# A change to a kernel

A Trainium2 kernel in Tile. Each change is traced through the code before it is run; then its result is given, and at the end why.

## The inputs

From the reference program:

~~~python
D_MODEL = 1024
BATCH = 1
SEQ = 256
DEPTH = 1
POOL_WIDTH = D_MODEL // 2
POOL_WINDOWS = (2, 4, 8, 16)
POOL_GROUPS = len(POOL_WINDOWS)
POOL_GC = POOL_WIDTH // POOL_GROUPS
HEAD_DIM = 64
ATTN_HEADS = (D_MODEL // 2) // HEAD_DIM
ATTN_WIDTH = ATTN_HEADS * HEAD_DIM
MOBA_BLOCK = 256
MOBA_TOPK = 3
QUERY_CHUNK = 64
ROPE_THETA = 500000.0
ROT_DIM = HEAD_DIM // 4
N_BRANCH = 2
IN_WIDTH = 2 * POOL_WIDTH + 4 * ATTN_WIDTH + N_BRANCH * D_MODEL
EPS = 1e-6
DEPTH_2 = 2
CHUNK = 64
Q_BLOCK = 128
N_HEADS_SB = 8
N_HEADS_DIFF = 4
N_HEADS_CHUNK = D_MODEL // HEAD_DIM
D_SB = N_HEADS_SB * HEAD_DIM
D_DIFF = N_HEADS_DIFF * 2 * HEAD_DIM
D_MIX = D_SB + D_DIFF
D_IN_EVEN = 3 * D_SB + 3 * D_DIFF
ROT_DIM_2 = HEAD_DIM // 4
LEFT_CHUNKS = 8
BAND = (LEFT_CHUNKS + 1) * CHUNK
REL_CLIP = 128
N_REL = 2 * REL_CLIP + 1
D_FF_DENSE = 2816
N_EXPERTS = 8
TOP_K = 2
D_FF_EXPERT = 3584
RMS_EPS = 1e-6
N_EVEN = (DEPTH_2 + 1) // 2
N_ODD = DEPTH_2 // 2
F32 = jnp.float32
DEPTH_3 = 2
def setup_inputs(seed=0):
    out = dict(first_inputs(seed))
    for name, value in second_inputs(seed + 1).items():
        if name != "x":
            out[name + "_2"] = value
    for name, value in third_inputs(seed + 2).items():
        if name != "x":
            out[name + "_3"] = value
    return out
def setup_inputs(seed=0):
    import zlib
    import numpy as np
    out = dict(_drawn_inputs(seed))
    spreads = {}
    factors = {'b_ada': 2.69,
     'ev_q_norm_2': 3.016,
     'od_attn_norm_2': 2.671,
     'od_q_norm_2': 3.609,
     'od_k_norm_2': 3.009,
     'nsa_pe_k_3': 64.0,
     'nsa_pe_v_3': 4.875,
     'norm_g_3': 3.029,
     'nsa_w_ck1_3': 4.294,
     'nsa_w_ck2_3': 4.076}
    for name, (base, spread) in spreads.items():
        noise = np.random.default_rng([zlib.crc32(name.encode()), seed]).standard_normal(out[name].shape)
        drawn = base * np.exp(spread * noise) if base else spread * noise
        out[name] = jnp.asarray(drawn.astype(out[name].dtype))
    for name, factor in factors.items():
        out[name] = (out[name] * factor).astype(out[name].dtype)
    return out
~~~

## The kernel

This version passes the check below. Parts that the changes do not touch are left out, as marked.

~~~python
import math
from collections import deque
from contextlib import ExitStack
import numpy as np
import concourse.bass as bass
import concourse.tile as tile
from concourse import mybir
F32 = mybir.dt.float32
F32R = mybir.dt.float32r
BF16 = mybir.dt.bfloat16
I32 = mybir.dt.int32
AF = mybir.ActivationFunctionType
ALU = mybir.AluOpType
AX = mybir.AxisListType.X
D = 1024
S = 256
EPS = 1e-6
N_RAW = 7
N_HL = 4
NEG = -1e30
ROWS = [("c", 8), ("b_ada", 24), ("g_final", 8), ("g_norm", 8), ("pool_scale", 4), ("ev_attn_norm_2", 8), ("ev_ffn_norm_2", 8),
        ("od_attn_norm_2", 8), ("od_ffn_norm_2", 8), ("norm_g_3", 16), ("od_q", 1), ("od_k", 1)]
VECS = ["ev_q_norm_2", "ev_k_norm_2", "ev_lambda_q1_2", "ev_lambda_k1_2", "ev_lambda_q2_2", "ev_lambda_k2_2", "ev_subln_2"]
N_ROWS = sum(n for _, n in ROWS)
def rope_cols(pos):
    inv = np.float32(500000.0) ** (-np.arange(0, 16, 2, dtype=np.float32) / np.float32(16))
    ang = pos.astype(np.float32)[:, None] * inv.astype(np.float32)[None, :]
    c, s = np.cos(ang).astype(np.float32), np.sin(ang).astype(np.float32)
    return np.concatenate([c, c], 1), np.concatenate([-s, s], 1)
def shape_constants():
    i = np.arange(128)
    p, f = i[:, None], i[None, :]
    neg = np.float32(NEG)
    z = np.float32(0)
    cst = [
        (p == f).astype(np.float32),
        np.where(p < f, z, neg),
        np.zeros((128, 128), np.float32),
        np.where(f <= p, z, -neg),
        np.zeros((128, 128), np.float32),
        np.where((p < 64) & (f >= 64), -neg, z),
        (p < f).astype(np.float32),
        -(p >= f).astype(np.float32),
        (p <= f).astype(np.float32),
        np.broadcast_to(f, (128, 128)).astype(np.float32),
    ]
    inv = (np.float32(500000.0) ** (-np.arange(0, 16, 2, dtype=np.float32) / np.float32(16))).astype(np.float32)
    cst.append(np.broadcast_to(np.tile(inv, 2)[None], (128, 16)))
    cst = np.ascontiguousarray(np.concatenate(cst, 1), dtype=np.float32)
    band = np.zeros((4, 256, 256), np.float32)
    t = np.arange(256)
    for g, w in enumerate((2, 4, 8, 16)):
        cnt = np.minimum(t + 1, w).astype(np.float32)
        inside = (t[:, None] <= t[None, :]) & (t[:, None] > t[None, :] - w)
        band[g] = np.where(inside, np.float32(1) / cnt[None, :], z) - np.eye(256, dtype=np.float32)
    b0 = band[:, :128, :].transpose(1, 0, 2).reshape(128, 1024)
    b1 = band[:, 128:, 128:].transpose(1, 0, 2).reshape(128, 512)
    band = np.ascontiguousarray(np.concatenate([b0, b1], 1))
    co, si = rope_cols(t)
    rope = np.stack([co, si], 1).reshape(2, 128, 2, 16).transpose(1, 0, 2, 3)
    cend = (i % 32) * 16 + 31
    cc, cs = rope_cols(cend)
    ropec = np.stack([cc, cs], 1)
    c32 = np.arange(32)
    valid = ((c32[None, :] * 16 + 31 <= t[:, None]) & (c32[None, :] < 15)).reshape(2, 128, 32).transpose(1, 0, 2)
    addm = np.where(valid, z, -neg)
    addm[:, :, 15:] = -2 * neg
    rope = np.concatenate([rope.reshape(128, 64), ropec.reshape(128, 32), valid.astype(np.float32).reshape(128, 64),
                           addm.reshape(128, 64)], 1)
    rope = np.ascontiguousarray(rope, dtype=np.float32)
    sel = np.zeros((128, 4, 128), np.float32)
    for g in range(4):
        for r in range(4):
            for c in range(32):
                sel[32 * g + c, g, 32 * r + c] = 1
    return {"cst": cst, "band": band, "rope": rope, "sel4": sel}
class K:
    def __init__(s, ctx, tc, A):
        s.tc, s.nc, s.A = tc, tc.nc, A
        nc = s.nc
        s.cp = ctx.enter_context(tc.tile_pool(name="consts", bufs=1))
        s.ring = ctx.enter_context(tc.tile_pool(name="ring", bufs=1))
        s.st = ctx.enter_context(tc.tile_pool(name="state", bufs=1))
        s.psp = ctx.enter_context(tc.tile_pool(name="psum", bufs=1, space=bass.MemoryType.PSUM))
        nc.scalar.preload_act_table_set("exp_and_others")
        s.nx = 0
        s.ahead = {}
# ... lines 88 to 93 stand in the diff
        v = lambda i: cst[:, i * 128:(i + 1) * 128]
        s.ident, s.strict, s.negtri, s.utri, s.iota = v(0), v(6), v(7), v(8), v(9)
        s.m_causal, s.m_chunk = cst[:, 256:512], cst[:, 512:768]
        rows = s.st.tile([128, 256], F32, tag="sq", name="rows", bufs=2)[:, 0:128]
        nc.sync.dma_start(out=rows[0:N_ROWS, :], in_=A["rows"])
        nc.scalar.dma_start(out=s.ident, in_=A["cst"][:, 0:128])
        s.ones = s.cp.tile([128, 128], F32, name="ones")
        nc.vector.memset(s.ones, 1.0)
        s.negones = s.cp.tile([128, 128], F32, name="negones")
        nc.vector.memset(s.negones, -1.0)
        p = s.ps("tp")
        nc.tensor.transpose(p[:, :N_ROWS], rows[:N_ROWS, :], s.ident[:N_ROWS, :N_ROWS])
        s.cs = s.cp.tile([128, 8, 2], F32R, name="cs")
        nc.vector.tensor_copy(s.cs[:, :, 0], p[:, :8])
        nc.vector.tensor_tensor(out=s.cs[:, :, 1], in0=p[:, :8], in1=s.cs[:, :, 0].bitcast(F32), op=ALU.subtract)
        cols = s.cp.tile([128, N_ROWS], F32, name="cols")
        nc.vector.tensor_copy(cols, p[:, :N_ROWS])
        s.col = {}
        r = 0
        for n, k in ROWS:
            s.col[n] = cols[:, r:r + k]
            r += k
        s.cst = cst
    def more_constants(s):
        nc = s.nc
        nc.sync.dma_start(out=s.cst[:, 128:], in_=s.A["cst"][:, 128:])
        cb = s.cp.tile([128, 4, 128], BF16, name="cb")
        nc.vector.tensor_copy(cb[:, 0:2], s.cst[:, :256].rearrange("p (a b) -> p a b", b=128))
        nc.vector.tensor_copy(cb[:, 2], s.strict)
        nc.vector.tensor_copy(cb[:, 3], s.ones)
        s.idb, s.m_strict, s.before, s.onesb = (cb[:, i] for i in range(4))
    def load_x(s):
        s.x0 = s.newx()
        x0 = s.A["x"].rearrange("a (t p) d -> p (a t) d", p=128)
        for t in range(2):
            s.nc.sync.dma_start(out=s.x0[:, t], in_=x0[:, t])
        return s.x0
    def ps(s, tag):
        return s.psp.tile([128, 512], F32, tag=tag, name="ps_" + tag, bufs={"mm": 4, "dn": 2, "tp": 2}[tag])
    def mm(s, out, lhsT, rhs, start=True, stop=True):
        s.nc.tensor.matmul(out, lhsT, rhs, start=start, stop=stop, skip_group_check=True)
    def newx(s):
        return s.st.tile([128, 2, D], F32, tag="x", name="x", bufs=2)
    def row(s, pool, ap, n, tag, bufs=1):
        t = pool.tile([128, n], F32, tag=tag, name=tag, bufs=bufs)
        s.nc.gpsimd.dma_start(out=t, in_=ap.partition_broadcast(128))
        return t
    def rsqrt(s, pool, a, n, scale, tag, pool_engine=False):
        v = s.nc.vector
        w = pool.tile([128, 4, n], F32, tag=tag, name=tag, bufs=2)
        b, y, q, h = (w[:, i] for i in range(4))
        v.tensor_scalar(b, a, scale, EPS, op0=ALU.mult, op1=ALU.add)
        v.tensor_scalar(y.bitcast(I32), b.bitcast(I32), 1, None, op0=ALU.arith_shift_right)
        v.tensor_scalar(y.bitcast(I32), y.bitcast(I32), -1, 0x5f3759df, op0=ALU.mult, op1=ALU.add)
        if pool_engine:
            v = s.nc.gpsimd
        v.tensor_scalar(h, b, -0.5, None, op0=ALU.mult)
        for _ in range(3):
            v.tensor_tensor(out=q, in0=y, in1=y, op=ALU.mult)
            v.tensor_tensor(out=q, in0=q, in1=h, op=ALU.mult)
            if pool_engine:
                v.tensor_scalar(q, q, 1.5, None, op0=ALU.add)
                v.tensor_tensor(out=y, in0=q, in1=y, op=ALU.mult)
# ... lines 157 to 173 stand in the diff
        out = []
# ... lines 175 to 188 stand in the diff
    def tok_src(s, W, kc, ch, c, w):
        return W[kc * 128:(kc + ch) * 128, c:c + w].rearrange("(k p) n -> p k n", p=128)
    def proj_tok(s, *a, **k):
        for _ in s.proj_tok_g(*a, **k):
            pass
    def proj_feat(s, *a, **k):
        for _ in s.proj_feat_g(*a, **k):
            pass
    def behind(s, *gens):
        s.bg.extend(gens)
    def fill(s, n):
        s.due += n
        while s.due >= 1 and s.bg:
            s.due -= 1
            if next(s.bg[0], s) is s:
                s.bg.popleft()
        if not s.bg:
            s.due = 0
    def flush(s):
        while s.bg:
            s.fill(1)
    def proj_tok_g(s, a, W, c0, n, evac, nt=2, after=None, tail=False):
        ah, al = a
        KC = W.shape[0] // 128
        for c in range(0, n, 512):
            w = min(512, n - c)
            ps = [s.ps("mm") for _ in range(nt)]
            last = tail and c + 512 >= n and KC <= 4
            got, n_ = [], 0
            for kc in range(0, KC, 4):
                ch = min(4, KC - kc)
                got += [(kc + k0, hi, lo) for k0, hi, lo in s.wload(s.tok_src(W, kc, ch, c0 + c, w), ch, w)]
                if last and kc + ch < KC:
                    continue
                for ts in ([(t,) for t in range(nt)] if last else [range(nt)]):
                    for k0, hi, lo in got:
                        ks = range(hi.shape[1])
                        for i, (x, y) in enumerate(((ah, hi), (al, hi), (ah, lo))):
                            for k in ks:
                                for t in ts:
                                    s.mm(ps[t][:, :w], x[:, k0 + k, t * 128:(t + 1) * 128], y[:, k],
                                         start=(k0 == 0 and i == 0 and k == 0),
                                         stop=(k0 + k == KC - 1 and i == 2))
                            n_ += len(ks)
                            if n_ % 4 == 0 and (k0 + k < KC - 1 or i < 2):
                                yield
                    if last:
                        evac(c, w, ts[0], ps[ts[0]][:, :w])
                        yield
                got = []
            if not last:
                for t in range(nt):
                    evac(c, w, t, ps[t][:, :w])
            if after is not None:
                after(c // 128, (c + w) // 128)
            yield
    def proj_feat_g(s, a, W, c0, n, evac):
        ah, al = a
        KC = W.shape[0] // 128
        w = 2048 // KC // 256 * 256
        f = 0
        for c in range(0, n, w):
            for b, hi, lo in s.wload(W[:, c0 + c:c0 + c + w].rearrange("(k p) n -> p k n", p=128), KC, w, by_col=True):
                for o in range(0, hi.shape[2], 128):
                    if f == 0:
                        ps = s.ps("mm").rearrange("p (f t) -> p f t", f=2)
                    for i, (x, y) in enumerate(((ah, hi), (al, hi), (ah, lo))):
# ... lines 256 to 262 left out
    def split(s, hi, lo, src):
        s.nc.scalar.activation(hi, src, AF.Copy)
        s.nc.vector.tensor_tensor(out=lo, in0=src, in1=hi.bitcast(F32), op=ALU.subtract)
    def hl(s, pool, shape, tag, bufs=1):
        tags = tag if isinstance(tag, list) else [tag + "h", tag + "l"]
        return [pool.tile(shape, F32R, tag=e, name=e, bufs=bufs) for e in tags]
    def to_T(s, pool, src, KC, tag, cols=None, shift=None, bufs=1):
        nc = s.nc
        h, l = s.hl(pool, [128, KC, 256], tag, bufs)
        for k in range(0, KC, 2):
            p = s.ps("tp").rearrange("p (f t) -> p f t", f=2)
            for f in range(2):
                for t in range(2):
                    nc.tensor.transpose(p[:, f, t * 128:(t + 1) * 128], src[:, t, (k + f) * 128:(k + f + 1) * 128],
                                        s.ident)
            if cols is None:
                s.split(h[:, k:k + 2], l[:, k:k + 2], p)
                continue
            for f in range(2):
                g = cols[:, k + f:k + f + 1]
                o = h[:, k + f]
                if shift is None:
# ... lines 285 to 293 left out
    def squares(s, x, ss, cols):
        for t in range(2):
            for i, (a, b) in enumerate(cols):
                q = s.st.tile([128, 512], BF16, tag="sq", name="sq", bufs=2)
                s.nc.scalar.activation(q[:, :b - a], x[:, t, a:b], AF.Square, accum_out=ss[:, t, a // 512:a // 512 + 1])
    def rstd(s, ss, pool_engine=False):
        t = s.st.tile([128, 2], F32, tag="ssum", name="ssum", bufs=2)
        s.nc.vector.tensor_tensor(out=t, in0=ss[:, :, 0], in1=ss[:, :, 1], op=ALU.add)
        return s.rsqrt(s.st, t, 2, 1.0 / D, "rs2", pool_engine)
# ... lines 303 to 310 left out
    def fill_T(s, h, x, k0, k1, cols=None, at=0):
        nc = s.nc
        for k in range(k0, k1, 2):
# ... lines 314 to 318 left out
            if cols is None:
# ... lines 320 to 347 left out
    def pairs_T(s, pool, src, n, tag, scale=None):
        o = pool.tile([128, n, 256], F32, tag=tag, name=tag)
        for k in range(0, n, 2):
            p = s.ps("tp").rearrange("p (f t) -> p f t", f=2)
            for f in range(2):
                for t in range(2):
                    s.nc.tensor.transpose(p[:, f, t * 128:(t + 1) * 128], src[:, t, (k + f) * 128:(k + f + 1) * 128],
                                          s.ident)
            if scale is not None:
# ... lines 357 to 360 left out
    def softmax(s, pool, q, k, sums, bias, negated=True, extra=()):
# ... lines 362 to 371 left out
        for t, (a, b) in enumerate(cut):
# ... lines 373 to 377 left out
        for t, (a, b) in enumerate(cut):
# ... lines 379 to 396 left out
    def qk_softmax_pv(s, pl, q, k, v, sums, bias, O, cc, negated=True, extra=()):
# ... lines 398 to 400 left out
    def scaled(s, out, O, ri):
        n = ri.shape[-1]
        s.nc.vector.tensor_tensor(out=out.rearrange("p (h d) -> p h d", h=n), in0=O.rearrange("p (h d) -> p h d", h=n),
                                  in1=ri[:, :, None].to_broadcast([128, n, O.shape[-1] // n]), op=ALU.mult)
    def causal(s):
        return s.m_causal[:, 128:256], s.m_causal
    def block1(s, x, _h, _close):
        nc, A = s.nc, s.A
        with s.tc.tile_pool(name="b1", bufs=1) as pl:
            Wada = A["w_ada"].rearrange("a k n -> (a k) n")
            def mod_rows(c):
                p = s.ps("mm")
                for i in range(2):
                    for k0, hi, lo in s.wload(s.tok_src(Wada, 4 * i, 4, c, 512), 4, 512):
                        for j, y in enumerate((hi, lo)):
                            for k in range(hi.shape[1]):
# ... lines 417 to 426 left out
            for half in range(2):
# ... lines 428 to 433 left out
                if half == 0:
# ... lines 435 to 438 left out
                    xn = pl.tile([128, 2, D], F32, tag="sq", name="xn")
                    nc.vector.tensor_scalar(xn[:, 0], x[:, 0], r[:, 0:1], None, op0=ALU.mult)
                    nc.scalar.activation(xn[:, 1], x[:, 1], AF.Copy, scale=r[:, 1:2])
            for half in range(2):
                with s.tc.high_priority():
                    pc = pcs[half]
                    hs = slice(half * 4, half * 4 + 4)
                    for j in range(2):
                        o = slice(j * 8 + half * 4, j * 8 + half * 4 + 4)
                        nc.vector.tensor_tensor(out=mod[:, o], in0=pc[:, 4 * j:4 * j + 4], in1=s.col["b_ada"][:, o], op=ALU.add)
                    nc.vector.scalar_tensor_tensor(out=G[:, hs], in0=mod[:, 8 + half * 4:12 + half * 4], scalar=1.0,
                                                   in1=s.col["g_norm"][:, hs], op0=ALU.add, op1=ALU.mult)
# ... lines 451 to 481 left out
            O = [s.ps("mm") for _ in range(2)]
# ... lines 483 to 509 left out
            nc.vector.tensor_scalar(psc, s.col["pool_scale"], 0.5, None, op0=ALU.mult)
# ... lines 511 to 528 left out
            gate = s.row(pl, A["b_ada"][0, 2048:3072], D, "v")
# ... lines 530 to 549 left out
            s.proj_feat(yp, A["w_pool_up"].rearrange("a k n -> (a k) n"), 0, D, ev_up(0))
            s.proj_feat(ya, A["w_attn_up"].rearrange("a k n -> (a k) n"), 0, D, ev_up2)
            gf = pl.tile([128, 8], F32, name="gf")
            nc.vector.tensor_tensor(out=gf, in0=s.col["g_final"], in1=s.col["ev_attn_norm_2"], op=ALU.mult)
            gr = s.row(pl, A["g_final"], D, "mb")
            xo = s.newx()
# ... lines 556 to 560 left out
            s.proj_tok(mg, A["w_out"].rearrange("a k n -> (a k) n"), 0, D, ev_out, after=blk, tail=True)
            r0 = cl()
            x1 = s.newx()
            ss1 = s.st.tile([128, 2, 2], F32, tag="ss", name="ss", bufs=2)
            for t in range(2):
                nc.vector.scalar_tensor_tensor(out=x1[:, t], in0=xo[:, t], scalar=r0[:, t:t + 1], in1=gr, op0=ALU.mult,
                                               op1=ALU.mult)
            s.squares(x1, ss1, [(0, 512), (512, 1024)])
            def close():
                r1 = s.rstd(ss1)
                r = s.st.tile([128, 2], F32, name="r01")
                nc.vector.tensor_tensor(out=r, in0=r0, in1=r1, op=ALU.mult)
# ... lines 573 to 577 left out
    def final_norm(s, pl, x, ss, g, tag="grow", bufs=1):
        gr = s.row(pl, g, D, tag, bufs)
        r = s.rstd(ss)
        xo = s.newx()
# ... lines 582 to 597 left out
    def sincos(s):
        nc, A = s.nc, s.A
        with s.tc.tile_pool(name="trig", bufs=1) as pl:
# ... lines 601 to 616 left out
            for bits in (8, 8, 8, 24):
                if bits < 24:
                    e = 2.0 ** (bits - 1 - math.floor(math.log2(rest)))
                    part = math.floor(rest * e) / e
                else:
                    part = float(np.float32(rest))
                rest -= part
                nc.vector.scalar_tensor_tensor(out=a, in0=k, scalar=-part, in1=a, op0=ALU.mult, op1=ALU.add)
# ... lines 625 to 633 left out
    def even_mixer(s, x, h, close):
        nc, A = s.nc, s.A
        s.nP = 4
        with s.tc.tile_pool(name="ev", bufs=1) as pl:
# ... lines 638 to 641 left out
            W = A["ev_w_in_2"].rearrange("a k n -> (a k) n")
# ... lines 643 to 647 left out
            s.proj_tok(h, W, 1536, 1536, ev_qkv)
# ... lines 649 to 673 left out
            def stick_qk(b):
                return s.proj_feat_g(h, W, b * 128, 256, lambda i, p: ev_qk(b + i, p))
            s.behind(s.proj_tok_g(h, W, 1024, 512, lambda c, w, t, p: nc.scalar.activation(
# ... lines 677 to 685 left out
            O = [s.ps("mm") for _ in range(2)]
            def stick(pi):
                po = s.ps("mm")
                for o in (0, 64):
# ... lines 690 to 706 left out
                    w = pl.tile([128, 512], F32, tag="th", name="W", bufs=2)[:, :384]
# ... lines 708 to 712 left out
            def diff(n):
# ... lines 714 to 722 left out
                for t, (a, b) in enumerate(((0, 128), (128, 384))):
# ... lines 724 to 748 left out
            xo = s.newx()
# ... lines 750 to 752 left out
            s.behind(s.proj_tok_g(odf, Wo[512:1024], 0, D, s.residual(x, xo)))
# ... lines 754 to 757 left out
            nh, blk, cl = s.open_norm(s.col["ev_ffn_norm_2"], xo)
            s.proj_tok(osb, Wo[0:512], 0, D, s.residual(xo, xo), after=blk, tail=True)
            return xo, nh, cl
    def dense_ffn(s, x, h, close):
        nc, A = s.nc, s.A
        with s.tc.tile_pool(name="ffn", bufs=1) as pl:
            R = s.row_of(pl, close(), "R")
            Rb = R[:, None, :].to_broadcast([128, 2, 256])
            Wg, Wu, Wd = (A[n].rearrange("a k n -> (a k) n") for n in ("ev_w_gate_2", "ev_w_up_2", "ev_w_down_2"))
            act = s.hl(pl, [128, 22, 256], "act")
            for c in range(0, 22, 2):
# ... lines 769 to 772 left out
                s.proj_feat(h, Wg, c * 128, 256, ev_gate)
# ... lines 774 to 777 left out
                s.proj_feat(h, Wu, c * 128, 256, ev_up)
            xo = s.newx()
            nh, blk, cl = s.open_norm(s.col["od_attn_norm_2"], xo)
            s.proj_tok(act, Wd, 0, D, s.residual(x, xo), after=blk)
            return xo, nh, cl
    def odd_mixer(s, x, h, close):
        nc, A = s.nc, s.A
        with s.tc.tile_pool(name="od", bufs=1) as pl:
            r = close()
            W = A["od_w_qkv_2"].rearrange("a k n -> (a k) n")
# ... lines 788 to 790 left out
            nc.vector.scalar_tensor_tensor(out=gk, in0=s.col["od_q"], scalar=0.125, in1=s.col["od_k"], op0=ALU.mult,
                                           op1=ALU.mult)
            on = pl.tile([128, 2, D], F32, name="on")
            sums = pl.tile([128, 2, 16], F32, name="sums")
            ri = pl.tile([128, 2, 16], F32, name="ri")
            def qk_g(qk, half):
                ev = lambda i: lambda c, w, t, p: nc.scalar.activation(qk[:, t, i], p, AF.Copy, scale=r[:, t:t + 1])
                return [s.proj_tok_g(h, W, i * D + half * 512, 512, ev(i)) for i in range(2)]
            def v_of(half):
                v = pl.tile([128, 2, 512], F32, tag="v", name="v", bufs=2)
                s.proj_tok(h, W, 2 * D + half * 512, 512,
                           lambda c, w, t, p: nc.scalar.activation(v[:, t], p, AF.Copy, scale=r[:, t:t + 1]))
                return v
            def biases(half):
                bias = pl.tile([128, 8, 256], F32, tag="bias", name="bias")
                nc.gpsimd.dma_start(out=bias, in_=bass.AP(tensor=F.tensor, offset=F.offset + half * 8 * 383,
# ... lines 807 to 810 left out
                O = [s.ps("mm") for _ in range(2)]
# ... lines 812 to 824 left out
            xo = s.newx()
# ... lines 826 to 848 left out
            T, after, cl = s.open_moe(pl, xo)
            s.proj_tok(oT, Wo[512:1024], 0, D, s.residual(xo, xo), after=after, tail=True)
            return xo, T, cl
    def open_moe(s, pl, xo):
        nc, A = s.nc, s.A
        gr = s.row(pl, A["od_ffn_norm_2"][0], D, "grow")
        rt = pl.tile([128, 8, 8], F32, name="rt")
        nc.gpsimd.dma_start(out=rt, in_=A["od_router_2"][0].rearrange("(k p) n -> p k n", p=128))
        T = s.hl(s.st, [128, 2, D], "h")
        ss = s.st.tile([128, 2, 2], F32, tag="ss", name="ss", bufs=2)
        pr = s.ps("dn")
        def after(k0, k1):
            cs = slice(k0 * 128, k1 * 128)
            xn = pl.tile([128, 2, 512], F32, tag="v", name="xn", bufs=2)
            for t in range(2):
                nc.vector.tensor_tensor(out=xn[:, t], in0=xo[:, t, cs], in1=gr[:, cs], op=ALU.mult)
                s.split(T[0][:, t, cs], T[1][:, t, cs], xn[:, t])
# ... lines 866 to 879 left out
        return T, after, lambda: (s.rstd(ss), pr)
    def fox(s, x, h, close):
        nc, A = s.nc, s.A
        with s.tc.tile_pool(name="fx", bufs=1) as pl:
# ... lines 884 to 888 left out
            W = A["fox_w_in_3"].rearrange("a k n -> (a k) n")
# ... lines 890 to 894 left out
            def gates():
                p = s.few(pl, h, W[:, 3072:3088], 16)
# ... lines 897 to 912 left out
                for i in range(3):
                    nc.vector.tensor_copy(oh[32 * i:32 * i + 16, :], s.ident[0:16, 0:16])
                    part = pl.tile([16, 256], BF16, tag="part", name="part", bufs=2)
                    nc.vector.tensor_copy(part, nct)
                    nc.vector.tensor_copy(c3[32 * i:32 * i + 16, :], part)
                    if i < 2:
                        nc.vector.tensor_tensor(out=nct, in0=nct, in1=part, op=ALU.subtract)
            qT = pl.tile([128, 8, 256], F32, name="qT")
            kT = pl.tile([128, 8, 256], F32, name="kT")
            v = pl.tile([128, 2, D], F32, name="v")
            y = pl.tile([128, 2, D], F32, name="y")
            zs = pl.tile([128, 2, D], F32, name="zs")
            sums = pl.tile([128, 2, 16], F32, name="sums")
            ri = pl.tile([128, 2, 16], F32, name="ri")
            def project(half):
# ... lines 928 to 932 left out
                return [s.proj_tok_g(h, W, 2 * D + half * 512, 512, lambda c, w, t, p: nc.scalar.activation(
                            v[:, t, hc], p, AF.Copy, scale=r[:, t:t + 1])),
                        s.proj_feat_g(h, W, half * 512, 512, to(qT, Rq)),
                        s.proj_feat_g(h, W, D + half * 512, 512, to(kT, R))]
# ... lines 937 to 942 left out
            for half in range(2):
                hc = slice(half * 512, half * 512 + 512)
                s.behind(*(project(1) if half == 0 else [s.gate_g(pl, h, W, 3088, zs, r)]))
                O = [s.ps("mm") for _ in range(2)]
# ... lines 947 to 961 left out
            return s.gated_out(pl, x, Wo, y, zs, s.col["norm_g_3"][:, 8:16], ("oa", "ob"))
    def few(s, pl, h, W, n):
        (_, hi, lo), = s.wload(W.rearrange("(k p) n -> p k n", p=128), 8, n)
        p = s.ps("tp")
        for i, (a, b) in enumerate(((h[0], hi), (h[1], hi), (h[0], lo))):
# ... lines 967 to 974 left out
    def gate_g(s, pl, h, W, c0, zs, r):
# ... lines 976 to 983 left out
        return s.proj_tok_g(h, W, c0, D, ev)
    def gated_out(s, pl, x, Wo, y, zs, cols, tags):
        nc = s.nc
        xo = s.newx()
        for half in range(2):
# ... lines 989 to 994 left out
            if half == 0:
                s.proj_tok(yT, Wo[0:512], 0, D, s.residual(x, xo))
        if cols is None:
# ... lines 998 to 1003 left out
        s.proj_tok(yT, Wo[512:1024], 0, D, s.residual(xo, xo), after=blk, tail=True)
        return xo, nh, cl
    def compress_g(s, pl, X, pe, w1, w2, out):
# ... lines 1007 to 1013 left out
        Lf = pl.tile([128, 2, D], F32, tag="zs", name="Lf").rearrange("p t d -> p (t d)")[:, 0:960].rearrange(
# ... lines 1015 to 1025 left out
        ph = s.ps("mm")
        for c in range(0, 16, 8):
            for k0, hi, lo in s.wload(w1[c * 128:(c + 8) * 128, :].rearrange("(k p) n -> p k n", p=128), 8, 256):
                for i, (a, b) in enumerate(((L[0], hi), (L[1], hi), (L[0], lo))):
# ... lines 1030 to 1046 left out
    def nsa(s, x, h, close):
        nc, A = s.nc, s.A
        with s.tc.tile_pool(name="ns", bufs=1) as pl:
# ... lines 1050 to 1052 left out
            W = A["nsa_w_in_3"].rearrange("a k n -> (a k) n")
# ... lines 1054 to 1061 left out
            def ev_kv(c, w, t, p):
                for i in range(2):
                    src = p[:, i * 256:(i + 1) * 256].rearrange("p (g d) -> p g d", d=64)[:, :, None, :]
                    o, src = dup[:, t, i], src.to_broadcast([128, 4, 2, 64])
                    if i:
                        nc.vector.tensor_scalar(o, src, r[:, t:t + 1], None, op0=ALU.mult)
                    else:
                        nc.scalar.activation(o, src, AF.Copy, scale=r[:, t:t + 1])
            s.proj_tok(h, W, D, 512, ev_kv)
# ... lines 1071 to 1082 left out
            kc, vc = (pl.tile([128, 2, 64], F32, name="c" + n) for n in "kv")
            q = pl.tile([128, 2, D], F32, name="q")
            kv = pl.tile([128, 2, 2, 512], F32, name="kv")
            s.behind(s.proj_tok_g(h, W, 0, D, lambda c, w, t, p: nc.scalar.activation(
                         q[:, t, c:c + w], p, AF.Copy, scale=rq[:, t:t + 1])),
                     s.proj_tok_g(h, W, 1536, 1024, lambda c, w, t, p: nc.scalar.activation(
                         kv[:, t, c // 512], p, AF.Copy, scale=r[:, t:t + 1])))
            s.fill(6)
            for n, X, o in zip("kv", Xs, (kc, vc)):
# ... lines 1092 to 1097 left out
            nc.vector.tensor_tensor(out=rt[:, 0], in0=kc[:, 0, 0:16], in1=tabc[:, 0], op=ALU.mult)
            nc.vector.tensor_tensor(out=rt[:, 1, 0:8], in0=kc[:, 0, 8:16], in1=tabc[:, 1, 0:8], op=ALU.mult)
            nc.vector.tensor_tensor(out=rt[:, 1, 8:16], in0=kc[:, 0, 0:8], in1=tabc[:, 1, 8:16], op=ALU.mult)
            nc.vector.tensor_tensor(out=kc[:, 0, 0:16], in0=rt[:, 0], in1=rt[:, 1], op=ALU.add)
            nc.vector.tensor_copy(kc[:, 1], kc[:, 0])
            p = s.ps("tp")
            nc.tensor.transpose(p[:, 0:128], kc.rearrange("p a d -> p (a d)"), s.ident)
# ... lines 1105 to 1109 left out
            zs = pl.tile([128, 2, D], F32, name="zs")
            gate = s.gate_g(pl, h, W, 2608, zs, r)
# ... lines 1112 to 1125 left out
            p = s.few(pl, h, W[:, 2560:2608], 48)
# ... lines 1127 to 1140 left out
            y = pl.tile([128, 2, D], F32, name="y")
            def compressed_g():
                for t in range(2):
                    ps = s.ps("mm")
# ... lines 1145 to 1158 left out
                                            op=ALU.mult)
                    yield
                    pt = s.ps("tp")
                    for g in range(4):
                        nc.tensor.transpose(pt[:, g * 128:(g + 1) * 128],
                                            Pc[:, 4 * g:4 * g + 4].rearrange("p h c -> p (h c)"), s.ident)
                    PcT = pl.tile([128, 4, 128], F32, tag="th", name="PcT", bufs=2)
                    nc.scalar.activation(PcT, pt.rearrange("p (g q) -> p g q", g=4), AF.Copy)
                    nc.vector.reciprocal(m[:, 2], m[:, 1])
                    nc.vector.tensor_tensor(out=m[:, 2], in0=m[:, 2], in1=g4[:, t, :, 0], op=ALU.mult)
                    yield
                    for half in range(2):
                        O = s.ps("mm")
                        for j in range(2):
                            g = half * 2 + j
                            s.mm(O[:, j * 256:j * 256 + 256], PcT[:, g], vb[:, g].rearrange("p r d -> p (r d)"))
                        s.scaled(y[:, t, half * 512:half * 512 + 512], O, m[:, 2, half * 8:half * 8 + 8])
                        yield
            sums = [pl.tile([128, 2, 16], F32, name=f"sums{b}") for b in range(2)]
            ri = [pl.tile([128, 2, 16], F32, name=f"ri{b}") for b in range(2)]
            s.bg.clear()
            s.behind(compressed_g())
            for half in range(2):
                for b in range(2):
                    O = [s.ps("mm") for _ in range(2)]
                    for j in range(8):
                        hd = half * 8 + j
                        o, pi, g = hd % 2 * 64, hd // 2, hd // 4
                        vcs = slice(g * 64, g * 64 + 64)
                        s.qk_softmax_pv(pl, qT[o:o + 64, pi], kTs[b][o:o + 64, g],
                                        (vs[b][:, 0, vcs], vs[b][:, 1, vcs]),
                                        [sums[b][:, t, hd:hd + 1] for t in range(2)], s.causal(), O,
                                        slice(j * 64, j * 64 + 64))
                        s.fill(1.6 if half == b == 0 else 0.5)
                    if half == b == 0:
                        s.flush()
                        s.behind(gate)
                    hh = slice(half * 8, half * 8 + 8)
                    nc.vector.reciprocal(ri[b][:, :, hh], sums[b][:, :, hh])
                    for t in range(2):
                        nc.vector.tensor_tensor(out=ri[b][:, t, hh], in0=ri[b][:, t, hh], in1=g4[:, t, hh, b + 1],
                                                op=ALU.mult)
                        tmp = pl.tile([128, 512], F32, tag="th", name="tmp", bufs=2)
                        s.scaled(tmp, O[t], ri[b][:, t, hh])
                        yy = y[:, t, half * 512:half * 512 + 512]
                        nc.gpsimd.tensor_tensor(out=yy, in0=yy, in1=tmp, op=ALU.add)
            s.flush()
            xo, _, ss = s.gated_out(pl, x, Wo, y, zs, None, ("q", "kv"))
            return s.final_norm(pl, xo, ss, A["final_g_3"][0] if A["final_g_3"].shape[0] == 1 else A["final_g_3"], "X",
                                2), None, None
    def moe(s, x, T, close):
# ... lines 1210 to 1215 stand in the diff
            io = s.iota[:, None, 0:8].to_broadcast([128, 2, 8])
            oh = pl.tile([128, 2, 2, 8], F32, name="oh")
            m = pl.tile([128, 2, 2], F32, name="mtop")
            w = pl.tile([128, 2, 8], F32, name="wtop")
            fi = pl.tile([128, 2], F32, name="fi")
            for j in range(2):
                nc.vector.tensor_reduce(out=m[:, j], in_=lg, axis=AX, op=ALU.max)
                mb = m[:, j, :, None].to_broadcast([128, 2, 8])
                nc.vector.tensor_tensor(out=w, in0=lg, in1=mb, op=ALU.is_lt)
                nc.vector.scalar_tensor_tensor(out=w, in0=w, scalar=16.0, in1=io, op0=ALU.mult, op1=ALU.add)
                nc.vector.tensor_reduce(out=fi, in_=w, axis=AX, op=ALU.min)
                nc.vector.tensor_tensor(out=oh[:, j], in0=io, in1=fi[:, :, None].to_broadcast([128, 2, 8]),
                                        op=ALU.is_equal)
                if j == 0:
                    nc.vector.scalar_tensor_tensor(out=lg, in0=oh[:, 0], scalar=NEG, in1=lg, op0=ALU.mult, op1=ALU.add)
            selt = pl.tile([128, 2, 8], BF16, name="selt")
            nc.vector.tensor_tensor(out=selt, in0=oh[:, 0], in1=oh[:, 1], op=ALU.add)
            pp = s.ps("mm")
            s.mm(pp[:, 0:16], s.before, selt.rearrange("p t e -> p (t e)"), stop=False)
            for t in range(2):
                s.mm(pp[:, 8 + 8 * t:24], s.onesb, selt[:, t, None, :].to_broadcast([128, 2 - t, 8]), start=False,
                     stop=t == 1)
            slot = pl.tile([128, 2, 8], F32, name="slot")
            nc.vector.scalar_tensor_tensor(out=slot, in0=pp[:, 0:16].rearrange("p (t e) -> p t e", t=2), scalar=1.0,
                                           in1=selt, op0=ALU.add, op1=ALU.mult)
            nc.vector.tensor_scalar(slot, slot, -1.0, None, op0=ALU.add)
            mc = pl.tile([128, 1], F32, name="mc")
            nc.vector.tensor_reduce(out=mc, in_=pp[:, 16:24], axis=AX, op=ALU.max)
            mi = pl.tile([1, 1], I32, name="mi")
            nc.vector.tensor_copy(mi, mc[0:1, :])
            gt = pl.tile([128, 2, 2], F32, name="gt")
            nc.vector.tensor_tensor(out=gt[:, 1], in0=m[:, 1], in1=m[:, 0], op=ALU.subtract)
            nc.scalar.activation(gt[:, 1], gt[:, 1], AF.Exp)
            s.tc.keep_in_program_order(nc.scalar.preload_act_table_set("silu_and_others"))
            nc.vector.tensor_scalar(gt[:, 0], gt[:, 1], 1.0, None, op0=ALU.add)
            nc.vector.reciprocal(gt[:, 0], gt[:, 0])
            nc.vector.tensor_tensor(out=gt[:, 1], in0=gt[:, 1], in1=gt[:, 0], op=ALU.mult)
            cr = pl.tile([128, 2, 8, 2], F32, name="cr")
            g_ = lambda j: gt[:, j, :, None].to_broadcast([128, 2, 8])
            nc.vector.tensor_tensor(out=cr[:, :, :, 0], in0=oh[:, 0], in1=g_(0), op=ALU.mult)
            nc.vector.tensor_tensor(out=w, in0=oh[:, 1], in1=g_(1), op=ALU.mult)
# ... lines 1257 to 1274 stand in the diff
        def gather(pair):
            Pe = pl.tile([128, 2, 256], F32R, tag="Pe", name="Pe")
            for e in range(2):
                for t in range(2):
                    nc.vector.tensor_scalar(Pe[:, t, e * 128:(e + 1) * 128], s.iota,
                                            slot[:, t, 2 * pair + e:2 * pair + e + 1], None, op0=ALU.is_equal)
            xg = s.hl(pl, [128, 8, 256], "xg")
            for k in range(0, 8, 2):
                for i in range(2):
                    p = s.ps("tp").rearrange("p (f t) -> p f t", f=2)
                    for f in range(2):
                        for t in range(2):
                            s.mm(p[:, f], T[i][:, t, (k + f) * 128:(k + f + 1) * 128], Pe[:, t], start=t == 0,
                                 stop=t == 1)
                    if i == 0:
                        nc.scalar.activation(xg[0][:, k:k + 2], p, AF.Copy)
                    else:
                        nc.vector.tensor_copy(xg[1][:, k:k + 2], p)
            Pf = Pe.bitcast(F32)
            pc = s.ps("tp")
            for e in range(2):
                for t in range(2):
                    s.mm(pc[:, 2 * e:2 * e + 2], Pf[:, t, e * 128:(e + 1) * 128], cr[:, t, 2 * pair + e],
                         start=t == 0, stop=t == 1)
            cw = pl.tile([128, 2, 2], F32, tag="cw", name="cw", bufs=2)
            nc.vector.tensor_copy(cw, pc[:, 0:4].rearrange("p (e c) -> p e c", e=2))
            PT = pl.tile([128, 2, 256], F32R, tag="PTe", name="PTe", bufs=2)
            p = s.ps("tp")
            for e in range(2):
                for t in range(2):
                    nc.tensor.transpose(p[:, e * 256 + t * 128:e * 256 + t * 128 + 128],
                                        Pf[:, t, e * 128:(e + 1) * 128], s.ident)
            nc.scalar.activation(PT, p.rearrange("p (e t) -> p e t", e=2), AF.Copy)
            return xg, cw, PT
        def gate_up(pair, e, c, xg, cw, act):
            ex = 2 * pair + e
            xe = [a[:, :, e * 128:e * 128 + 128] for a in xg]
            rs = cw[:, e, 1:2]
            sg = pl.tile([128, 512], F32, tag="sg", name="sg", bufs=2)
            s.proj_tok(xe, Wg[ex], c, 512, lambda c_, w, t, p: nc.scalar.activation(sg, p, AF.Silu, scale=rs), nt=1)
            def ev_up(c_, w, t, p):
                nc.vector.scalar_tensor_tensor(out=sg, in0=p, scalar=rs, in1=sg, op0=ALU.mult, op1=ALU.mult)
                pt = s.ps("tp")
                for f in range(4):
                    nc.tensor.transpose(pt[:, f * 128:(f + 1) * 128], sg[:, f * 128:(f + 1) * 128], s.ident)
                s.split(act[0], act[1], pt.rearrange("p (f t) -> p f t", f=4))
            s.proj_tok(xe, Wu[ex], c, 512, ev_up, nt=1)
        pend, pairs, out = deque(), {}, {}
        def down(pair, e, c, act):
            ex = 2 * pair + e
            _, cw, PT = pairs[pair]
            if c == 0:
                out["pd"] = [s.ps("dn") for _ in range(2)]
                if e == 0:
# ... lines 1329 to 1340 stand in the diff
                o = ys[0][:, e, j * 512:(j + 1) * 512]
                nc.scalar.activation(o, pd[j], AF.Copy, scale=cw[:, e, 0:1])
                nc.vector.scalar_tensor_tensor(out=ys[1][:, e, j * 512:(j + 1) * 512], in0=pd[j],
                                               scalar=cw[:, e, 0:1], in1=o.bitcast(F32), op0=ALU.mult,
                                               op1=ALU.subtract)
            if e == 1:
                out["late"] = PT, ys
        def scatter(PT, ys, blk=None):
            for j in range(2):
                for t in range(2):
                    p = s.ps("tp")
                    for e in range(2):
                        for i in range(2):
                            s.mm(p, PT[:, e, t * 128:(t + 1) * 128], ys[i][:, e, j * 512:(j + 1) * 512],
                                 start=(e == 0 and i == 0), stop=(e == 1 and i == 1))
                    xs = x[:, t, j * 512:(j + 1) * 512]
                    nc.vector.tensor_tensor(out=xs, in0=p, in1=xs, op=ALU.add)
                if blk is not None:
                    blk(4 * j, 4 * j + 4)
        pairs[0] = gather(0)
        for pair in range(4):
            for e in range(2):
                for c in range(0, 3584, 512):
                    act = s.hl(pl, [128, 4, 128], "act", 3)
                    gate_up(pair, e, c, *pairs[pair][:2], act)
                    pend.append((pair, e, c, act))
                    if "late" in out:
                        scatter(*out.pop("late"))
                    if len(pend) > 2:
                        if e == 1 and c == 3072 and pair < 3:
                            pairs[pair + 1] = gather(pair + 1)
                        down(*pend.popleft())
        while pend:
            down(*pend.popleft())
        if cols is None:
            scatter(*out["late"])
            return x, None, None
        nh, blk, cl = s.open_norm(cols, x)
        scatter(*out["late"], blk)
        return x, nh, cl
STAGES = ("b1", "ev", "ffn", "od", "moe", "fox", "nsa")
def body(ctx, tc, A, stages=STAGES):
    s = K(ctx, tc, A)
    s.constants()
    x = None
    if stages[0] != "b1":
        x = s.load_x()
        s.more_constants()
    if "ev" in stages and "b1" not in stages:
        s.sincos()
    h = close = None
    first = stages[0]
    if first == "moe":
        pl = ctx.enter_context(tc.tile_pool(name="mz", bufs=1))
# ... lines 1395 to 1397 left out
    elif first != "b1":
        c = {"ev": s.col["ev_attn_norm_2"], "ffn": s.col["ev_ffn_norm_2"], "od": s.col["od_attn_norm_2"],
             "fox": s.col["norm_g_3"][:, 0:8], "nsa": s.col["norm_g_3"][:, 8:16]}[first]
# ... lines 1401 to 1424 left out
def kernel(**inputs):
# ... lines 1426 to 1429 left out
    A = {n: nc.dram_tensor(n + "_dram", a.shape, mybir.dt.from_np(a.dtype), kind="ExternalInput").ap()
         for n, a in arrays.items()}
    A["out"] = nc.dram_tensor("out_0_dram", (1, S, D), F32, kind="ExternalOutput").ap()
# ... lines 1433 to 1437 left out
~~~

## The check

Each version is built for the chip and then run in the instruction-level simulator with its race detector on. The run must end, and the outputs must be finite and agree with the reference within bounds. A version can fail by a data race, a semaphore race, a deadlock, NaN or inf, wrong values, a read of memory that it has not written, or a refusal by the build. The simulator fills memory that was never written with NaN and refuses most reads of bytes that still belong to an earlier tile. Tile gives a tile its slot at its first write; tiles of one tag take their slots in the order in which the code first writes them, while other ready work may be reordered; a deadlock over slots is found when the kernel is built. The race detector takes semaphore waits and drains, with what follows from them, as order. Queue order serves between TensorE's matmuls and transposes, except in the row-tile case below; on another engine it does not order a compute instruction's write after an earlier compute instruction's read, whatever the distance. It also counts as data races, when nothing orders them, two engines on one PSUM bank and 32-partition quadrant, reads included; two matmuls from different row tiles of one tiling mode into one bank and quadrant; and two Pool instructions in which different Q7 cores both read or both write the same 16 partitions, the cores being counted from each operand's start partition. A wait on an engine's compute instruction covers its earlier compute instructions. Most reads of SBUF or PSUM bytes last written under another tensor's name are refused, padding included.

## Change 1, to the kernel above

~~~diff
--- before.py
+++ after.py
@@ -88,6 +88,7 @@
         s.bg, s.due = deque(), 0
         s.nP = 3
         s.spare = False
+        s.ready, s.slots = {}, deque([None])
     def constants(s):
         nc, A = s.nc, s.A
         cst = s.cp.tile([128, 1296], F32, name="cst")
@@ -157,17 +158,24 @@
             else:
                 v.scalar_tensor_tensor(out=y, in0=q, scalar=1.5, in1=y, op0=ALU.add, op1=ALU.mult)
         return y
-    def wraw(s, src, a, b, raw=None):
+    def wraw(s, src, a, b):
         key = (src.tensor.name, src.offset)
         if key in s.ahead:
             return s.ahead.pop(key)
-        raw = s.ring.tile([128, 2048], F32, tag="raw", name="raw", bufs=N_RAW) if raw is None else raw
+        slot = s.slots[0]
+        s.slots.rotate(-1)
+        raw = s.ring.tile([128, 2048], F32, tag="raw", name="raw", bufs=N_RAW) if slot is None else slot()
         v = raw[:, :a * b].rearrange("p (a b) -> p a b", a=a)
         s.nc.sync.dma_start(out=v, in_=src)
         return v
-    def prefetch(s, src, a, b, raw=None):
-        s.ahead[(src.tensor.name, src.offset)] = s.wraw(src, a, b, raw)
+    def prefetch(s, src, a, b):
+        s.ahead[(src.tensor.name, src.offset)] = s.wraw(src, a, b)
+    def presplit(s, src, a, b):
+        s.ready[(src.tensor.name, src.offset)] = s.wload(src, a, b)
     def wload(s, src, a, b, by_col=False):
+        key = (src.tensor.name, src.offset)
+        if key in s.ready:
+            return s.ready.pop(key)
         raw = None if s.spare else s.wraw(src, a, b)
         n = max(1, a * b // 1024)
         da, db = (a, b // n) if by_col else (a // n, b)
@@ -175,14 +183,13 @@
         for i in range(n):
             at = slice(i * db, i * db + db) if by_col else slice(i * da, i * da + da)
             cut = lambda z: z[:, :, at] if by_col else z[:, at]
-            v = lambda tag, dt: s.ring.tile([128, 1024], dt, tag=tag, name=tag, bufs=N_HL)[:, :da * db].rearrange(
-                "p (a b) -> p a b", a=da)
+            shape = lambda z: z[:, :da * db].rearrange("p (a b) -> p a b", a=da)
             if s.spare:
-                part = v("lo", F32)
+                part = shape(s.part())
                 s.nc.sync.dma_start(out=part, in_=cut(src))
             else:
                 part = cut(raw)
-            hi, lo = v("hi", F32R), v("lo", F32R)
+            hi, lo = (shape(s.ring.tile([128, 1024], F32R, tag=e, name=e, bufs=N_HL)) for e in ("hi", "lo"))
             s.split(hi, lo, part)
             out.append((at.start, hi, lo))
         return out
@@ -1210,6 +1217,10 @@
         nc, A = s.nc, s.A
         with s.tc.tile_pool(name="moe", bufs=1) as pl:
             r, pr = close()
+            more = lambda: pl.tile([128, 2048], F32, tag="more", name="more", bufs=2)
+            spare = lambda: s.newx().rearrange("p a b -> p (a b)")
+            s.slots = deque([spare] + [more] * 2 + [None] * N_RAW)
+            s.part = lambda: pl.tile([128, 1024], F32, tag="part", name="part")
             lg = pl.tile([128, 2, 8], F32, name="lg")
             for t in range(2):
                 nc.vector.tensor_scalar(lg[:, t], pr[:, t * 8:t * 8 + 8], r[:, t:t + 1], None, op0=ALU.mult)
@@ -1257,18 +1268,22 @@
             nc.vector.tensor_tensor(out=cr[:, :, :, 0], in0=cr[:, :, :, 0], in1=w, op=ALU.add)
             nc.vector.tensor_copy(cr[:, :, :, 1], r[:, :, None].to_broadcast([128, 2, 8]))
             Wg, Wu = A["od_we_gate_2"][0], A["od_we_up_2"][0]
-            first = [(W, c, kc) for c in range(0, 1024, 512) for W in (Wg, Wu) for kc in (0, 4)]
-            for i, (W, c, kc) in enumerate(first + [(Wg, 1024, 0)]):
-                s.prefetch(s.tok_src(W[0], kc, 4, c, 512), 4, 512, s.newx().rearrange("p a b -> p (a b)") if i == 0 else None)
+            first = [s.tok_src(W[0], kc, 4, c, 512) for c in range(0, 1536, 512) for W in (Wg, Wu) for kc in (0, 4)]
+            for i, src in enumerate(first[:12]):
+                s.prefetch(src, 4, 512)
+                if i == 0:
+                    s.presplit(src, 4, 512)
             most = nc.values_load(mi[0:1, 0:1], min_val=0, max_val=256,
                                   skip_runtime_bounds_check_because="a count of at most 256 tokens")
             with s.tc.If(most > 128):
-                keep, s.ahead, s.spare = s.ahead, {}, True
+                keep, s.ahead, s.ready, s.spare = (s.ahead, s.ready), {}, {}, True
                 slot2 = pl.tile([128, 2, 8], F32, name="slot2")
                 nc.vector.tensor_scalar(slot2, slot, -128.0, None, op0=ALU.add)
                 s.experts(pl, x, T, slot2, cr)
-                s.ahead, s.spare = keep, False
-            return s.experts(pl, x, T, slot, cr, s.col["norm_g_3"][:, 0:8])
+                (s.ahead, s.ready), s.spare = keep, False
+            done = s.experts(pl, x, T, slot, cr, s.col["norm_g_3"][:, 0:8])
+            s.slots = deque([None])
+            return done
     def experts(s, pl, x, T, slot, cr, cols=None):
         nc, A = s.nc, s.A
         Wg, Wu, Wd = (A[n][0] for n in ("od_we_gate_2", "od_we_up_2", "od_we_down_2"))
@@ -1329,12 +1344,12 @@
                     out["ys"] = s.hl(pl, [128, 2, D], "ys")
             pd, ys = out["pd"], out["ys"]
             for f in range(0, 4, 2):
-                r0 = c + f * 128
-                for k, hi, lo in s.wload(Wd[ex, r0:r0 + 256, :].rearrange("(k p) n -> p k n", p=128), 2, D):
+                b0 = c // 128 + f
+                for k, hi, lo in s.wload(Wd[ex, b0 * 128:b0 * 128 + 256, :].rearrange("(k p) n -> p k n", p=128), 2, D):
                     for i, (a, b) in enumerate(((act[0], hi), (act[1], hi), (act[0], lo))):
                         for j in range(2):
-                            s.mm(pd[j], a[:, f + k], b[:, 0, j * 512:(j + 1) * 512], start=(r0 + k == 0 and i == 0),
-                                 stop=(r0 + k == 3329 and i == 2))
+                            s.mm(pd[j], a[:, f + k], b[:, 0, j * 512:(j + 1) * 512], start=(b0 + k == 0 and i == 0),
+                                 stop=(b0 + k == 27 and i == 2))
             if c < 3072:
                 return
             for j in range(2):
~~~

### Trace

1. The hunks.
- `__init__`: adds `s.ready` and `s.slots = deque([None])`.
- `wraw`/`prefetch`/`presplit`: the raw buffer comes from the rotating `s.slots`; `presplit` stores split `hi`/`lo` tiles in `s.ready`.
- `wload`: in spare mode the staging tile is `s.part()` instead of tag `lo`; `hi`/`lo` keep `bufs=N_HL` = 4.
- `moe` head: tag `more` ([128, 2048] F32, bufs 2), tag `part` ([128, 1024] F32) in pool `moe`; the slot list is spare, more, more, then 7 `raw`.
- `moe` prefetch: 12 prefetches instead of 9; the first is presplit; `s.ready` is swapped around the `If`; `s.slots` is reset afterwards.
- `down`: index `b0` in 128-row blocks; new `start`/`stop` conditions.

2. Stages outside `moe`. `s.slots[0]` is `None` and rotating a one-element deque changes nothing, so `wraw` takes tag `raw` as before. `s.ready` is empty there. The `hi`/`lo` tiles have the same tags, dtype and shape as `v("hi", F32R)` gave.

3. `down` indices. For c = 0, f = 0: b0 = 0, rows 0:256. For c = 1536, f = 2: b0 = 14, rows 1792:2048. For c = 3072, f = 2: b0 = 26, rows 3328:3584. `wload(..., 2, D)` has n = 2048 // 1024 = 2, da = 1, so k is 0 or 1. `start` fires at b0 + k = 0, i = 0, as `r0 + k == 0` did. The old stop constant 3329 is r0 = 3328, k = 1; the new is 26 + 1 = 27. Both name the same matmul, and b0 is even, so 27 is reached once.

4. Prefetch keys. `first` has 3 × 2 × 2 = 12 entries: for c in 0, 512, 1024 the order is Wg kc0, Wg kc4, Wu kc0, Wu kc4. `gate_up` for expert 0 calls `proj_tok` on `Wg[ex]` then `Wu[ex]`, KC = 8, with `tok_src(W, kc, 4, c, 512)` for kc 0 and 4, giving the same 12 keys.

5. Slot assignment of the prefetches. The deque has 10 entries and `wraw` rotates once per miss.
- i = 0: spare, a tag `x` tile (`bufs=2`).
- i = 0 presplit: `wload` calls `wraw`, which returns at `s.ahead.pop(key)` before any rotation; n = 2, so two `hi` and two `lo` tiles are written, reading the spare tile.
- i = 1, 2: `more` slots 1 and 2.
- i = 3 to 9: the seven `raw` slots.
- i = 10: the deque has come round, so spare again, a second new `x` tile.
- i = 11: `more` again, a third tile of a tag with `bufs=2`.

The count is 12 loads over 10 entries. The presplit frees one buffer, which covers 11.

6. Does load i = 10 get a slot? Tag `x` holds the live residual `x` in one slot. The other slot holds tile i = 0, whose only readers are the two `s.split` calls of the presplit, traced before the `If`. Once they finish the slot is free, and the DMA for i = 10 takes it. The splits need `hi`/`lo` slots held by `odd_mixer` tiles whose matmuls come earlier, so nothing cycles here.

7. Does load i = 11 get a slot? Its first write is `s.nc.sync.dma_start(out=v, in_=src)` for Wu, c = 1024, kc = 4, traced before `with s.tc.If(most > 128)`. Both `more` slots are occupied:
- i = 1 (Wg, c 0, kc 4) sits in `s.ahead`;
- i = 2 (Wu, c 0, kc 0) sits in `s.ahead`.

Who reads them? Inside the `If`, `keep, s.ahead, s.ready, s.spare = (s.ahead, s.ready), {}, {}, True` hides both dictionaries, and `raw = None if s.spare` bypasses `wraw`. So the first readers are the `s.split` calls in the second `s.experts(...)`, after the `If`. A slot is released only after all accessors of its tile. An `If` is scheduled as a discrete unit, and instructions inside it are not interleaved with those outside. The DMA for i = 11 is traced on the near side, the release it needs depends on splits traced on the far side.

8. Could that DMA simply be scheduled after the `If`? The printed lines give it no such place: it is issued in the block before the branch, and the `If` body issues its own `s.nc.sync.dma_start(out=part, ...)` on the same sync queue behind it. Its own reader, the split for Wu c = 1024, comes after the splits of i = 1, so without the `If` the order would resolve: split i = 1, release, load i = 11. With the `If` between them, the block before the branch cannot complete until a `more` slot frees, and the freeing splits cannot start until the branch is passed. The old code stayed exactly within its buffers: 9 loads = 1 spare + 8 requests with the first entry of `first` on the spare tile. Checking that count: i = 0 spare, i = 1 to 8 is eight `raw` tiles against `N_RAW = 7`. That disagrees with the constant, and is resolved next.

9. Resolving the count. The old `first` had `range(0, 1024, 512)`, 2 × 2 × 2 = 8 entries, plus `(Wg, 1024, 0)`: 9 loads, 1 spare, 8 `raw` tiles, 7 slots, all read only after the `If`. The passing kernel therefore already had one pre-branch load with no free slot until a post-branch split ran, and it built and ran. The reasoning of steps 7 and 8 predicts a deadlock for that version too, so it is wrong: a load without a slot is evidently deferred until its slot is released. Load i = 11 is in the same position: it needs only split i = 1, the second `wload` after the branch, and it is the first-written next tile of tag `more`.

10. `hi`/`lo` inside the `If`. The presplit holds 2 of 4 slots of each tag across the branch. Inside, each `wload` makes 2 `hi` and 2 `lo`; in `proj_tok_g`, `got` holds one `wload` (KC = 8, `last` false), so 2 free slots suffice. Moving `part` off tag `lo` is what makes this fit. `part` has one slot: DMA, split, release, next DMA. No cycle.

11. Rotation after the branch. Twelve rotations leave the deque at index 2: more, 7 × raw, spare, more. The first miss is `down`'s Wd load after three `gate_up` calls, when all 12 prefetched tiles have been split. Later tiles are each read by the splits traced directly after their DMA. Spare tiles cycle through the one free `x` slot, each written under tag `x` before its read; `moe` returns the same `x`. `s.slots = deque([None])` restores later stages.

12. Space. Pool `moe` grows by 2 × 8 KiB + 4 KiB = 20 KiB per partition. The total cannot be formed, since several pools' lines are left out.

13. Weighing. Indices and keys are unchanged in effect. The oversubscribed `more` load matches a one-over case that step 9 shows resolves by deferral; its read is ordered behind its own DMA, and its slot behind the split of i = 1. The riskiest new access is that twelfth prefetch, closed by the early `s.split(hi, lo, part)` of Wg kc 4 after the branch; next come the 20 KiB of growth and the presplit tiles held across the `If`. The forecast is a pass, with a slot deadlock the main alternative.

Verdict before the run: it passes the check (chance of passing: 57 in 100).

### Result

The version deadlocked.

~~~text
DeadlockException: Deadlock detected!
Tile raw_16057 (needed by I-16058, InstDMACopy from kernel.py::169) is waiting for a slot of tag 'raw' (without tag= or offset=, a tile's tag is its name) of pool 'ring' (bufs=7); all of that tag's slots are held by raw_6384, raw_6386, raw_6388, raw_6390, raw_6392, raw_6394, raw_6396.
Tile x_16229 (needed by I-16230, InstDMACopy from kernel.py::169) is waiting for a slot of tag 'x' (without tag= or offset=, a tile's tag is its name) of pool 'state' (bufs=2); all of that tag's slots are held by x_5196, x_6398.
Tile more_6400 (needed by I-6401, InstDMACopy from kernel.py::169) is waiting for a slot of tag 'more' (without tag= or offset=, a tile's tag is its name) of pool 'moe' (bufs=2); all of that tag's slots are held by more_6380, more_6382.
Tile hi_6487 (needed by I-6409, BassTileConditionalBlock from kernel.py::1278) is waiting for a slot of tag 'hi' (without tag= or offset=, a tile's tag is its name) of pool 'ring' (bufs=4); only 2 of that tag's slots are held (by hi_6372, hi_6376), but this control-flow block can't start until as many are free as its body uses.
If the tiles on a line above must be live at the same time, raise bufs= for their tag or give some of them another tag.
  line 1448, in kernel: with tile.TileContext(nc) as tc:
~~~

## Trying a fix

The fourth line of the message decides: `hi_6487` is wanted by the conditional block I-6409, and two of the four `hi` slots are held by `hi_6372` and `hi_6376`. These are the two tiles that `s.presplit` writes at `i == 0`; their readers are matmuls of the second `s.experts`, after the `If`. The body writes two `hi` tiles at each `wload` over all four slots, so the block waits for more than two and those readers wait for the block. `more_6400` is load 11, whose slot is freed by a split after the block; the waiting `raw` and `x` tiles are later loads. The block must start with no presplit tile held. Raising `N_HL` would likely let the body use more slots too, and separate tags cost 16 KiB, so the presplit moves behind the restoration of `s.ahead`.

~~~diff
--- before.py
+++ after.py
@@ -1270,8 +1270,6 @@
             Wg, Wu = A["od_we_gate_2"][0], A["od_we_up_2"][0]
             first = [s.tok_src(W[0], kc, 4, c, 512) for c in range(0, 1536, 512) for W in (Wg, Wu) for kc in (0, 4)]
-            for i, src in enumerate(first[:12]):
+            for src in first:
                 s.prefetch(src, 4, 512)
-                if i == 0:
-                    s.presplit(src, 4, 512)
             most = nc.values_load(mi[0:1, 0:1], min_val=0, max_val=256,
                                   skip_runtime_bounds_check_because="a count of at most 256 tokens")
@@ -1282,4 +1280,5 @@
                 s.experts(pl, x, T, slot2, cr)
                 (s.ahead, s.ready), s.spare = keep, False
+            s.presplit(first[0], 4, 512)
             done = s.experts(pl, x, T, slot, cr, s.col["norm_g_3"][:, 0:8])
             s.slots = deque([None])
~~~

No `hi` or `lo` tile now crosses the block, so its body can have all four slots. The presplit still comes before `gather(0)` and its key is still popped by the first `wload`. Loads 10 and 11 now both wait for splits after the `If`; the passing kernel already deferred one `raw` load that way. The main risks are this second deferral and the 20 KiB added to pool `moe`, whose total rests on left-out lines. Chance of passing: 77 in 100.

The patched version passed the check.

The run confirms that the block starts once no presplit tile is held across it, and that loads 10 and 11 can be deferred past it; the patched version was not run on a chip. The patch cures the fault. It gives up the split before the branch, and with it load 10 there. "The block must start with no presplit tile held" is too strong: by the rule in the message, tags of the body's own in `wload` should also let it start, if their space fits.

## Why change 1 failed

The rule that decides the case comes from the message: a control-flow block "can't start until as many are free as its body uses". The presplit holds part of the `hi` and `lo` tags before the branch, and the tiles' last readers come after it.

In the kernel before the change the body also used `hi` and `lo`, but nothing was split ahead, so all four slots of each tag came free.

The kernel does not build, so no chip run exists.

On a chip. The build stops while the instructions are being ordered, so no program exists and nothing reaches a chip.

The trace in hindsight. Step 10 visited the place and closed it wrongly: "so 2 free slots suffice". It counted the tiles live at once, as for code outside a branch, and assumed that the `If` could be entered with part of a tag held. Step 7 had already noted that the block is scheduled as a discrete unit. The printed code showed that the presplit tiles are the first `hi`/`lo` tiles held across the branch, and that the body allocates many tiles of those tags. That was an open risk and deserved first rank.

The same step's "Moving `part` off tag `lo` is what makes this fit" falls with it. Step 5 ended on "The presplit frees one buffer, which covers 11", which holds for a count of eleven loads but not for load 11: the buffer freed is the `x` slot, which load 10 takes, and load 11 asks for a `more` slot, of which none is free.

Step 8 claimed that the block before the branch cannot complete without a `more` slot, and that the old code stayed exactly within its buffers. Step 9 withdrew both on the ground of the kernel before the change, and its counts hold (9 loads, 8 `raw` tiles, 7 slots). The patched version bears step 9 out: it keeps all twelve prefetches before the branch, two of them now without a free slot, and it passed. Step 13 named the wrong access as riskiest; the presplit tiles came only third in its list.

To carry over. When a change leaves tiles that are written before a `tc.If` and last used after it, check whether the body allocates under the same tag. As the message puts it, the block "can't start until as many are free as its body uses", so the count of tiles live at once inside the body does not close the question.
